# A change to a kernel

A Trainium2 kernel in Tile. Each change is traced through the code before it is run; then its result is given, and at the end why.

## The inputs

From the reference program:

~~~python
D_MODEL = 1024
BATCH = 1
SEQ = 2048
DEPTH = 1
HEAD_DIM = 64
A_HEADS = D_MODEL // 128
B_HEADS = D_MODEL // 256
C_HEADS = D_MODEL // 256
A_DIM = A_HEADS * HEAD_DIM
B_DIM = B_HEADS * HEAD_DIM
C_DIM = C_HEADS * HEAD_DIM
D_MIX = A_DIM + B_DIM + C_DIM
IN_SPLITS = (A_DIM, A_DIM, A_DIM, A_HEADS, 2 * B_DIM, B_DIM, B_HEADS, B_HEADS, B_DIM, C_DIM, C_DIM, C_DIM, C_DIM)
IN_WIDTH = 3 * A_DIM + A_HEADS + 4 * B_DIM + 2 * B_HEADS + 4 * C_DIM
Q_BLOCK = 128
MLSTM_CHUNK = 64
HGRN_CHUNK = 16
MLSTM_CONV = 4
FFN_CONV = 3
D_FF = ((8 * D_MODEL // 3 + 255) // 256) * 256
EPS = 1e-6
kernel_name = "hymba_fox_mlstm_hgrn2_trunk"
_drawn_inputs = setup_inputs
def setup_inputs(seed: int = 0) -> dict:
    key = jax.random.key(seed)
    ks = jax.random.split(key, 16)
    f32 = jnp.float32
    nrm = lambda k, shape, s: jax.random.normal(k, shape, f32) * s
    gate_offsets = jnp.concatenate([
        jnp.zeros((3 * A_DIM,), f32), jnp.linspace(1.0, 4.0, A_HEADS, dtype=f32),
        jnp.zeros((3 * B_DIM + B_HEADS,), f32), jnp.linspace(3.0, 6.0, B_HEADS, dtype=f32),
        jnp.zeros((B_DIM + 4 * C_DIM,), f32)])
    return {
        "x": nrm(ks[0], (BATCH, SEQ, D_MODEL), 1.0),
        "lb_logits": nrm(ks[1], (DEPTH, C_DIM), 0.5),
        "norm_mix_g": 1.0 + nrm(ks[2], (DEPTH, D_MODEL), 0.02),
        "w_in": nrm(ks[3], (DEPTH, D_MODEL, IN_WIDTH), D_MODEL ** -0.5),
        "b_in": nrm(ks[4], (DEPTH, IN_WIDTH), 0.02) + gate_offsets,
        "a_q_g": 1.0 + nrm(ks[5], (DEPTH, HEAD_DIM), 0.02),
        "a_k_g": 1.0 + nrm(ks[6], (DEPTH, HEAD_DIM), 0.02),
        "b_conv_w": nrm(ks[7], (DEPTH, MLSTM_CONV, 2 * B_DIM), MLSTM_CONV ** -0.5),
        "out_g": 1.0 + nrm(ks[8], (DEPTH, D_MIX), 0.02),
        "w_out": nrm(ks[9], (DEPTH, D_MIX, D_MODEL), D_MIX ** -0.5),
        "norm_ffn_g": 1.0 + nrm(ks[10], (DEPTH, D_MODEL), 0.02),
        "w_up": nrm(ks[11], (DEPTH, D_MODEL, 2 * D_FF), D_MODEL ** -0.5),
        "ffn_conv_w": nrm(ks[12], (DEPTH, FFN_CONV, 2 * D_FF), FFN_CONV ** -0.5),
        "ffn_conv_b": nrm(ks[13], (DEPTH, 2 * D_FF), 0.02),
        "w_down": nrm(ks[14], (DEPTH, D_FF, D_MODEL), D_FF ** -0.5),
    }
def setup_inputs(seed=0):
    import zlib
    import numpy as np
    out = dict(_drawn_inputs(seed))
    spreads = {}
    factors = {'a_q_g': 5.271, 'a_k_g': 5.204, 'out_g': 4.353, 'norm_ffn_g': 4.767, 'ffn_conv_b': 4.729}
    for name, (base, spread) in spreads.items():
        noise = np.random.default_rng([zlib.crc32(name.encode()), seed]).standard_normal(out[name].shape)
        drawn = base * np.exp(spread * noise) if base else spread * noise
        out[name] = __import__('jax').numpy.asarray(drawn.astype(out[name].dtype))
    for name, factor in factors.items():
        out[name] = (out[name] * factor).astype(out[name].dtype)
    return out
~~~

## The kernel

This version passes the check below. Parts that the changes do not touch are left out, as marked.

~~~python
from contextlib import ExitStack
import numpy as np
import concourse.bass as bass
import concourse.tile as tile
from concourse import mybir
from concourse._compat import with_exitstack
F32 = mybir.dt.float32
F32R = mybir.dt.float32r
BF16 = mybir.dt.bfloat16
U8 = mybir.dt.uint8
I32 = mybir.dt.int32
AF = mybir.ActivationFunctionType
ALU = mybir.AluOpType
AX = mybir.AxisListType
PSUM = bass.MemoryType.PSUM
DRAM = bass.MemoryType.DRAM
P = 128
T = 2048
D = 1024
DT = D // P
HD = 64
AH = 8
BH = 4
CH = 4
DFF = 2816
NP = DFF // P
BLK = 512
NBLK = T // BLK
HALF = 1024
EPS = 1e-6
NEG = -1e30
SB, PVB, PFB, SKEW, VB = 2, 1, 4, 2, 2
RZ, RA = 1.8, 2
LEAD0, LEAD = 6, 20
OFF_AQ, OFF_AK, OFF_AV, OFF_AF = 0, 512, 1024, 1536
OFF_BQK, OFF_BV, OFF_BI, OFF_BF, OFF_BO = 1544, 2056, 2312, 2316, 2320
OFF_CQ, OFF_CF, OFF_CI, OFF_CG = 2576, 2832, 3088, 3344
def shape_consts():
    i = np.arange(P)
    ident = np.eye(P, dtype=np.float32)
    mnat = np.where(i[None, :] > i[:, None], np.float32(NEG), np.float32(0)).astype(np.float32)
    mtr = np.where(i[None, :] < i[:, None], np.float32(NEG), np.float32(0)).astype(np.float32)
    s, t = i[:, None], i[None, :]
    masks = []
    h = 1
    while h < P:
        masks.append((s // (2 * h) == t // (2 * h)) & ((s // h) % 2 == 0) & ((t // h) % 2 == 1))
        h *= 2
    cmask = np.stack(masks, 0).astype(np.float32)
    selm = np.zeros((2 * BH, BH, P), np.float32)
    sel2 = np.zeros((BH, 2, P), np.float32)
    for h in range(BH):
        selm[BH + h, h, :] = 1.0
        sel2[h, h // 2, (h % 2) * HD : (h % 2 + 1) * HD] = 1.0
    return {
        "ident": ident,
        "mnat": mnat,
        "mtr": mtr,
        "cmask": cmask,
        "selm": selm,
        "sel2": sel2,
    }
class K:
    def __init__(self, ctx, tc, a, out):
        self.ctx, self.tc, self.nc, self.a, self.out = ctx, tc, tc.nc, a, out
        self.n = 0
    def nm(self, s):
        self.n += 1
        return f"{s}_{self.n}"
    def t(self, pool, shape, dt=F32, tag=None, bufs=None):
        kw = {} if bufs is None else {"bufs": bufs}
        return pool.tile(list(shape), dt, tag=tag, name=self.nm(tag), **kw)
def rms_scale(k, pool, out, ss, n, epsf, tag):
    nc = k.nc
    shp = list(ss.shape)
    ms = k.t(pool, shp, tag=tag + "m")
    h = k.t(pool, shp, tag=tag + "h")
    u = k.t(pool, shp, tag=tag + "u")
    nc.vector.tensor_scalar(out=ms, in0=ss, scalar1=1.0 / n, scalar2=EPS * epsf, op0=ALU.mult, op1=ALU.add)
    nc.vector.tensor_scalar(out=h, in0=ms, scalar1=-0.5, scalar2=None, op0=ALU.mult)
    nc.vector.tensor_scalar(
        out=out.bitcast(I32), in0=ms.bitcast(I32), scalar1=-0.5, scalar2=float(0x5F3759DF), op0=ALU.mult, op1=ALU.add
    )
    for _ in range(3):
        nc.vector.tensor_tensor(u, out, out, op=ALU.mult)
        nc.vector.tensor_tensor(u, u, h, op=ALU.mult)
        nc.vector.scalar_tensor_tensor(out, u, 1.5, out, op0=ALU.add, op1=ALU.mult)
def norm_to_T(k, pool, psum, ptag, x, gb, hi, lo, tok, xn=None):
    nc = k.nc
    ss = k.t(pool, [P, 1], tag="nss")
    if xn is None:
        xn = k.t(pool, [P, D], tag="xn")
        junk = xn
    else:
        junk = k.t(pool, [P, D], BF16, tag="z", bufs=3)
    nc.scalar.activation(junk, x, AF.Square, accum_out=ss)
    rstd = k.t(pool, [P, 1], tag="nrs")
    rms_scale(k, pool, rstd, ss, D, 1.0, "n")
    nc.vector.scalar_tensor_tensor(xn, x, rstd, gb, op0=ALU.mult, op1=ALU.mult)
    for q in range(2):
        ps = k.t(psum, [P, 4, P], tag=ptag, bufs=2)
        for j in range(4):
            dt = 4 * q + j
            nc.tensor.transpose(ps[:, j, :], xn[:, dt * P : (dt + 1) * P], k.ident)
        h = hi[:, 4 * q : 4 * q + 4, tok : tok + P]
        nc.scalar.activation(h, ps, AF.Copy)
        nc.vector.tensor_tensor(lo[:, 4 * q : 4 * q + 4, tok : tok + P], ps, h.bitcast(F32), op=ALU.subtract)
def load_split(k, wp, src, tag="w", n=2):
    nc = k.nc
    width = src.shape[1]
    hi = k.t(wp, [P, DT, width], F32R, tag=tag + "hi")
    lo = k.t(wp, [P, DT, width], F32R, tag=tag + "lo")
    for q in range(0, DT, n):
        raw = k.t(wp, [P, n, width], tag=tag + "raw")
        nc.sync.dma_start(raw, src[q * P : (q + n) * P, :].rearrange("(dt p) c -> p dt c", p=P))
        h = hi[:, q : q + n, :]
        nc.scalar.activation(h, raw, AF.Copy)
        nc.gpsimd.tensor_tensor(lo[:, q : q + n, :], raw, h.bitcast(F32), op=ALU.subtract)
    return hi, lo
def mm3(nc, out, lhs, rhs, n, lsl, rsl):
    for i in range(n):
        for j, (a, b) in enumerate(((0, 0), (0, 1), (1, 0))):
            nc.tensor.matmul(out, lsl(lhs[a], i), rsl(rhs[b], i), start=(i == 0 and j == 0), stop=(i == n - 1 and j == 2))
def z_norm(k, hf, pz, wp, psum, spare=()):
    hts = []
    for b in range(2):
        hi = k.t(pz, [P, DT, BLK], F32R, tag="hhi")
        lo = k.t(pz, [P, DT, BLK], F32R, tag="hlo")
        for tt in range(4):
            t0 = hf * HALF + b * BLK + tt * P
            xp, tag, bufs = ((wp, "wraw", 2), *spare)[(4 * b + tt) % (1 + len(spare))]
            x = k.t(xp, [P, D], tag=tag, bufs=bufs)
            k.nc.sync.dma_start(x, k.a["x"][0, t0 : t0 + P, :])
            norm_to_T(k, pz, psum, "t", x, k.gmix, hi, lo, tt * P, xn=x)
        hts.append((hi, lo))
    return hts
def z_groups(k, hf, hts, pz, wp, psum):
    nc = k.nc
    w_in, b_in = k.a["w_in"][0], k.a["b_in"][0]
    def nat_mm(ps, w, b, tt):
        mm3(nc, ps, hts[b], w, DT, lambda x, i: x[:, i, tt * P : (tt + 1) * P], lambda x, i: x[:, i, :])
    def ct_group(off, dst, r0, c):
        w = load_split(k, wp, w_in[:, off : off + 256], n=4)
        for b in range(2):
            for ct in range(2):
                ps = k.t(psum, [P, BLK], tag="w")
                mm3(nc, ps, w, hts[b], DT, lambda x, i: x[:, i, ct * P : (ct + 1) * P], lambda x, i: x[:, i, :])
                st = k.t(pz, [P, BLK], tag="z", bufs=3)
                nc.scalar.activation(st, ps, AF.Identity, bias=k.col[:, c + ct : c + ct + 1])
                t0 = hf * HALF + b * BLK
                nc.sync.dma_start(dst[r0 + ct * P : r0 + (ct + 1) * P, t0 : t0 + BLK], st)
                yield ct == 1
# ... lines 153 to 230 left out
    for i in order:
        for end in groups[i]:
            yield
            if end:
                break
def qk_norm_T(k, pz, psum, z, kind, g, t0):
    nc = k.nc
    hi = k.t(pz, [P, 2, 2 * P], F32R, tag="h", bufs=3)
# ... lines 239 to 245 left out
    nc.gpsimd.tensor_tensor(z8, z8, rstd.unsqueeze(2).broadcast_to([P, 8, HD]), op=ALU.mult)
    gcol = k.gq if kind == "q" else k.gk
    dhi, dlo = (k.s_qh, k.s_ql) if kind == "q" else (k.s_kh, k.s_kl)
    ps = k.t(psum, [P, 2, 2 * P], tag="t", bufs=2)
# ... lines 250 to 257 left out
    nc.scalar.activation(hi, ps, AF.Copy, scale=gcol)
    nc.vector.scalar_tensor_tensor(lo, ps, gcol, hi.bitcast(F32), op0=ALU.mult, op1=ALU.subtract)
    for dst, src in ((dhi, hi), (dlo, lo)):
# ... lines 261 to 263 left out
def log_sigmoid(k, lf, z):
    nc = k.nc
    n = z.shape[0]
    nc.vector.scalar_tensor_tensor(lf, z, -1.0, z, op0=ALU.mult, op1=ALU.max)
    nc.scalar.activation(lf, lf, AF.Tanh, scale=0.5)
    nc.scalar.activation(lf, lf, AF.Ln, scale=0.5, bias=k.half[0:n])
    nc.vector.scalar_tensor_tensor(lf, z, 0.0, lf, op0=ALU.min, op1=ALU.add)
def gates_a(k, pz, pr, blk):
    nc = k.nc
    A = slice(0, AH)
    def g(n, dt=F32):
        return k.t(pz, [P, BLK], dt, tag=f"g{n}", bufs=1)
    z, lf, cs, fc, fl = g(0), g(1), g(2), g(3, F32R), g(4, F32R)
# ... lines 277 to 285 left out
def gates_b(k, pz, pr, blk):
    nc = k.nc
    G, F = slice(0, 4), slice(32, 36)
    def g(n, dt=F32):
        return k.t(pz, [P, BLK], dt, tag=f"g{n}", bufs=1)
    def ch4(x):
        return x.rearrange("p (c l) -> p c l", l=P)
# ... lines 293 to 325 left out
def phase_b(k, blk, pb, psum):
    nc = k.nc
    t0 = blk * BLK
# ... lines 329 to 372 left out
        cs = slice(c * P, (c + 1) * P)
# ... lines 374 to 390 left out
        ps = [k.t(psum, [P, 2, P], tag="b") for _ in range(2)]
# ... lines 392 to 443 left out
    finish_heads(k, pb, num, r, gate, 1.0, t0, 512)
def finish_heads(k, pb, num, r, gate, epsf, t0, col):
    nc = k.nc
    sq = k.t(pb, [P, 16, HD], tag="p4", bufs=2)
    nc.scalar.activation(sq, num, AF.Square)
    ss = k.t(pb, [P, 16], tag="f_ss")
    nc.vector.tensor_reduce(ss, sq, axis=AX.X, op=ALU.add)
    if r is not None:
        nc.vector.tensor_tensor(ss, ss, r, op=ALU.mult)
        nc.vector.tensor_tensor(ss, ss, r, op=ALU.mult)
    s = k.t(pb, [P, 16], tag="f_s")
    rms_scale(k, pb, s, ss, HD, epsf, "f")
    if r is not None:
        nc.vector.tensor_tensor(s, s, r, op=ALU.mult)
    nc.vector.tensor_tensor(sq, num, s.unsqueeze(2).broadcast_to([P, 16, HD]), op=ALU.mult)
    nc.gpsimd.tensor_tensor(sq, sq, gate.rearrange("p c (h d) -> p (c h) d", d=HD), op=ALU.mult)
    nc.sync.dma_start(
        k.s_y[t0 // BLK][:, col : col + 256].rearrange("(tt p) c -> p tt c", p=P),
        sq.rearrange("p (c h) d -> p c (h d)", h=4),
    )
def phase_c(k, blk, pb, psum):
    nc = k.nc
    t0 = blk * BLK
    v = k.t(pb, [P, 4, 256], tag="v", bufs=VB)
    nc.sync.dma_start(v, k.s_n[t0 : t0 + BLK, 512:768].rearrange("(tt p) c -> p tt c", p=P))
    oc = k.t(pb, [P, 4, 2, 2, HD], tag="nd")
    for j in range(2):
        zq = k.t(pb, [P, BLK], tag="ld", bufs=2)
        nc.sync.dma_start(zq, k.s_c[j * P : (j + 1) * P, t0 : t0 + BLK])
        th = k.t(pb, [P, BLK], tag="ld", bufs=2)
        nc.sync.dma_start(th, k.s_c[256 + j * P : 256 + (j + 1) * P, t0 : t0 + BLK])
        nc.scalar.activation(th, th, AF.Tanh, scale=0.5)
        kk = k.t(pb, [P, BLK], tag="c", bufs=4)
        nc.vector.tensor_scalar(
            out=kk, in0=th, scalar1=k.lbn[:, j : j + 1], scalar2=k.lbb[:, j : j + 1], op0=ALU.mult, op1=ALU.add
        )
        tot = k.t(pb, [P, BLK], tag="c", bufs=4)
        nc.vector.tensor_scalar(
            out=tot, in0=th, scalar1=k.lbb[:, j : j + 1], scalar2=k.lba[:, j : j + 1], op0=ALU.mult, op1=ALU.add
        )
        q = k.t(pb, [P, BLK], tag="c", bufs=4)
        nc.scalar.activation(q, zq, AF.Tanh, scale=0.5)
        nc.vector.scalar_tensor_tensor(q, q, 1.0, zq, op0=ALU.add, op1=ALU.mult)
        att = [k.t(pb, [P, 4, P], tag="att", bufs=2) for i in range(2)]
        def level(lv):
            for i in range(2):
                r = slice(i * HD, (i + 1) * HD)
                ps = k.t(psum, [P, 4, P], tag="b")
                for c in range(4):
                    cs = slice(c * P, (c + 1) * P)
                    nc.tensor.matmul(ps[:, c, :], kk[r, cs], q[r, cs], start=True, stop=True)
                if lv < 0:
                    nc.vector.tensor_tensor(att[i], ps, k.cdiag.unsqueeze(1).broadcast_to([P, 4, P]), op=ALU.mult)
                else:
                    nc.vector.copy_predicated(att[i], k.cmask[:, lv, :].unsqueeze(1).broadcast_to([P, 4, P]), ps)
        level(-1)
        yield
        nc.vector.tensor_tensor(q, q, tot, op=ALU.mult)
        h, lv = 1, 0
        while h < P:
            level(lv)
            yield
            nb = BLK // (2 * h)
            t2 = tot.rearrange("p (n two) -> p n two", two=2)
            q3 = q.rearrange("p (n two h) -> p n two h", two=2, h=h)
            k3 = kk.rearrange("p (n two h) -> p n two h", two=2, h=h)
            nc.vector.tensor_tensor(
                q3[:, :, 1, :], q3[:, :, 1, :], t2[:, :, 0:1].broadcast_to([P, nb, h]), op=ALU.mult
            )
            nc.vector.tensor_tensor(
                k3[:, :, 0, :], k3[:, :, 0, :], t2[:, :, 1:2].broadcast_to([P, nb, h]), op=ALU.mult
            )
            nt = k.t(pb, [P, nb], tag=f"c_t{1 + lv % 2}")
            nc.vector.tensor_tensor(nt, t2[:, :, 0], t2[:, :, 1], op=ALU.mult)
            tot = nt
            h *= 2
            lv += 1
        for c in range(4):
            yield
            cs = slice(c * P, (c + 1) * P)
            po = [k.t(psum, [P, HD], tag="b") for _ in range(2)]
            for i in range(2):
                vh = v[:, c, (2 * j + i) * HD : (2 * j + i + 1) * HD]
                nc.tensor.matmul(po[i], att[i][:, c, :], vh, start=True, stop=False)
            for i in range(2):
                r = slice(i * HD, (i + 1) * HD)
                nc.tensor.matmul(po[i], q[r, cs], k.cstate[r, j, :], start=False, stop=True)
            for i in range(2):
                nc.scalar.activation(oc[:, c, j, i], po[i], AF.Copy)
            pk = k.t(psum, [P, P], tag="b")
            nc.tensor.transpose(pk, kk[:, cs], k.ident)
            kn = k.t(pb, [P, P], tag="c_kn")
            nc.scalar.activation(kn, pk, AF.Copy)
            pu = k.t(psum, [P, P], tag="b")
            nc.tensor.matmul(pu, kn, v[:, c, j * P : (j + 1) * P], start=True, stop=True)
            for i in range(2):
                r = slice(i * HD, (i + 1) * HD)
                nc.vector.scalar_tensor_tensor(
                    k.cstate[r, j, :],
# ... lines 543 to 548 left out
    gate = k.t(pb, [P, 4, 256], tag="p4", bufs=2)
    for c in range(0, 4, 2):
        gz = k.t(pb, [P, 2, 256], tag="ld", bufs=2)
        gc = gate[:, c : c + 2, :]
        nc.sync.dma_start(gz, k.s_n[t0 + c * P : t0 + (c + 2) * P, 768:1024].rearrange("(tt p) c -> p tt c", p=P))
        nc.scalar.activation(gc, gz, AF.Tanh, scale=0.5)
        nc.vector.scalar_tensor_tensor(gc, gc, 1.0, gz, op0=ALU.add, op1=ALU.mult)
    nc.gpsimd.tensor_tensor(gate, gate, k.gbc[:, 256:512].unsqueeze(1).broadcast_to([P, 4, 256]), op=ALU.mult)
    finish_heads(k, pb, oc.rearrange("p c j i d -> p (c j i) d"), None, gate, 4.0, t0, 768)
def att_prep(k, h, pa, psum, st):
    nc = k.nc
    r = slice(h * HD, (h + 1) * HD)
    QA, KA, QB, KB = (k.t(pa, [P, T], F32R, tag=t) for t in ("QA", "KA", "QB", "KB"))
    V = k.t(pa, [P, 16, 130], F32R, tag="V")
    st.update(QA=QA, KA=KA, QB=QB, KB=KB, V=V, h=h, o=None)
    def ld(dst, src):
        nc.sync.dma_start(dst.bitcast(F32), src)
    ld(QB[0:64], k.s_qh[r])
    ld(KB[0:64], k.s_kh[r])
    ld(QB[64:66], k.s_one[0:2])
    ld(KB[64:66], k.s_fc[h])
    ld(KB[66:67], k.s_one[2:3])
    ld(QA[0:64], k.s_qh[r])
    ld(QA[64:128], k.s_ql[r])
    ld(KA[0:64], k.s_kl[r])
    ld(KA[64:128], k.s_kh[r])
    ld(V, k.s_v[:, h, :].rearrange("(jt p) c -> p jt c", p=P))
    for qb in range(4):
        mx = k.t(pa, [P, 4, 4], tag="mx")
        if qb < 3:
            nc.vector.memset(mx, NEG)
        for i in range(4):
            q0 = qb * BLK + i * P
            for kb in range(qb + 1):
                last = kb == qb
                n = P * (i + 1) if last else BLK
                nn = max(n, 256)
                ps = k.t(psum, [P, BLK], tag="m", bufs=2)
                nc.tensor.matmul(
                    ps[:, 0:nn], QB[0:66, q0 : q0 + P], KB[0:66, kb * BLK : kb * BLK + nn], start=True, stop=not last
                )
                if last:
                    nc.tensor.matmul(ps[:, n - P : n], k.identb, k.mnat, start=False, stop=True)
                nc.vector.tensor_reduce(mx[:, i, kb : kb + 1], ps[:, 0:n], axis=AX.X, op=ALU.max)
                if i < 3 or not last:
                    yield
        m4 = k.t(pa, [P, 4], tag="m4")
        nc.vector.tensor_reduce(m4, mx, axis=AX.X, op=ALU.max)
        pm = k.t(psum, [4, P], tag="m", bufs=2)
        nc.tensor.transpose(pm, m4, k.ident)
        mr = k.t(pa, [4, P], F32R, tag="mr")
        nc.vector.tensor_copy(mr, pm)
        nc.sync.dma_start(
            QB[66:67, qb * BLK : (qb + 1) * BLK].bitcast(F32).rearrange("o (i q) -> o i q", q=P), mr.bitcast(F32)
        )
        yield
def att_scores(k, st, pa, psum, qb, j):
    nc = k.nc
    QA, KA, QB, KB = (st[x] for x in ("QA", "KA", "QB", "KB"))
    js = slice(j * P, (j + 1) * P)
    d = max(j - 4 * qb, 0)
    c0 = min(d * P, 256)
    q0 = d * P
    qs = slice(qb * BLK + c0, (qb + 1) * BLK)
    ps = k.t(psum, [P, BLK], tag="s", bufs=SB)
    nc.tensor.matmul(ps[:, c0:], KB[0:67, js], QB[0:67, qs], start=True, stop=False)
    nc.tensor.matmul(ps[:, c0:], KA[:, js], QA[:, qs], start=False, stop=j < 4 * qb)
    if j >= 4 * qb:
        nc.tensor.matmul(ps[:, q0 : q0 + P], k.identb, k.mtr, start=False, stop=d < 3)
        if d == 3:
            nc.tensor.matmul(ps[:, c0:q0], k.identb, k.allneg, start=False, stop=True)
    pf = k.t(pa, [P, BLK], tag="pf", bufs=PFB)
    nc.scalar.activation(pf[:, c0:], ps[:, c0:], AF.Exp)
    ph = k.t(pa, [P, BLK], F32R, tag="ph", bufs=PFB)
    if j % 2:
        nc.vector.tensor_copy(ph[:, c0:], pf[:, c0:])
    else:
        nc.scalar.activation(ph[:, c0:], pf[:, c0:], AF.Copy)
    pl = k.t(pa, [P, BLK], F32R, tag="pl", bufs=PFB)
    eng = nc.vector if j % 3 == 2 else nc.gpsimd
    eng.tensor_tensor(pl[:, c0:], pf[:, c0:], ph[:, c0:].bitcast(F32), op=ALU.subtract)
    return c0, ph, pl
def att_values(k, st, pa, psum, qb, j, c0, ph, pl):
    nc = k.nc
    V = st["V"]
    if j == 0:
        st["po"] = k.t(psum, [65, BLK], tag="pv", bufs=PVB)
        if qb == 0:
            st["o"] = k.t(pa, [P, 16, 65], tag="ao")
    po, o = st["po"], st["o"]
    nj = 4 * qb + 4
    nc.tensor.matmul(po[:, c0:], V[:, j, 0:65], ph[:, c0:], start=j == 0, stop=False)
    nc.tensor.matmul(po[0:64, c0:], V[:, j, 65:129], ph[:, c0:], start=False, stop=False)
    nc.tensor.matmul(po[:, c0:], V[:, j, 0:65], pl[:, c0:], start=False, stop=j == nj - 1)
    if j < nj - 1:
        return
    oT = k.t(pa, [65, BLK], tag="oT", bufs=1)
    nc.scalar.activation(oT, po, AF.Copy)
    pt = k.t(psum, [P, 4, 65], tag="m", bufs=2)
    for tt in range(4):
        nc.tensor.transpose(pt[:, tt, :], oT[:, tt * P : (tt + 1) * P], k.ident[0:65, 0:65])
    nc.vector.tensor_copy(o[:, 4 * qb : 4 * qb + 4, :], pt)
    if st["h"] == AH - 1:
        att_finish(k, st["h"], pa, o, 4 * qb, 4)
    elif qb == 3:
        att_finish(k, st["h"], pa, o, 0, 16)
def att_finish(k, h, pa, o, t0, n):
    nc = k.nc
    o = o[:, t0 : t0 + n, :]
    r = slice(h * HD, (h + 1) * HD)
    num = o[:, :, 0:64]
    rl = k.t(pa, [P, n], tag="rl")
    nc.vector.reciprocal(rl, o[:, :, 64])
    sq = k.t(pa, [P, n, HD], tag="asq", bufs=1)
    nc.scalar.activation(sq, num, AF.Square)
    ss = k.t(pa, [P, n], tag="ass")
    nc.vector.tensor_reduce(ss, sq, axis=AX.X, op=ALU.add)
    nc.vector.tensor_tensor(ss, ss, rl, op=ALU.mult)
    nc.vector.tensor_tensor(ss, ss, rl, op=ALU.mult)
    s = k.t(pa, [P, n], tag="as")
    rms_scale(k, pa, s, ss, HD, 1.0, "a")
    nc.vector.tensor_tensor(s, s, rl, op=ALU.mult)
    nc.vector.tensor_tensor(sq, num, s.unsqueeze(2).broadcast_to([P, n, HD]), op=ALU.mult)
    nc.gpsimd.tensor_tensor(sq, sq, k.ga[:, r].unsqueeze(1).broadcast_to([P, n, HD]), op=ALU.mult)
    for i in range(0, n, 4):
        nc.sync.dma_start(
            k.s_y[(t0 + i) // 4][:, h * HD : (h + 1) * HD].rearrange("(tt p) d -> p tt d", p=P), sq[:, i : i + 4, :]
        )
def attention(k, pa, psum):
    sts = [{} for _ in range(AH)]
    def preps():
        for h in range(AH):
            yield from att_prep(k, h, pa, psum, sts[h])
    prep = preps()
    for _ in range(LEAD0):
        next(prep)
        yield
    lead, pend = LEAD0, []
    for st in sts:
        for qb in range(4):
            for j in range(4 * qb + 4):
                pend.append((st, pa, psum, qb, j, *att_scores(k, st, pa, psum, qb, j)))
                if len(pend) > SKEW:
                    att_values(k, *pend.pop(0))
                for _ in range(2 if lead < LEAD else 1):
                    next(prep, None)
                    lead += 1
                lead -= 1
                yield
    for x in pend:
        att_values(k, *x)
    yield
def w_out_load(k, pw):
    nc = k.nc
    whi = k.t(pw, [P, DT, D], F32R, tag="wohi")
    wlo = k.t(pw, [P, DT, D], F32R, tag="wolo")
    for ct in range(DT):
        raw = k.t(pw, [P, D], tag="woraw")
        nc.sync.dma_start(raw, k.a["w_out"][0, ct * P : (ct + 1) * P, :])
        nc.scalar.activation(whi[:, ct, :], raw, AF.Copy)
        nc.gpsimd.tensor_tensor(wlo[:, ct, :], raw, whi[:, ct, :].bitcast(F32), op=ALU.subtract)
    return whi, wlo
def phase_out(k, w, po, psum):
    nc, a = k.nc, k.a
    order = list(range(8, 16)) + list(range(8))
    def load(i):
        y = k.t(po, [P, D], tag="yin")
        nc.sync.dma_start(y, k.s_y[i // 4][i % 4 * P : (i % 4 + 1) * P, :])
        nc.sync.dma_start(k.x2[:, i % 8, :], a["x"][0, i * P : (i + 1) * P, :])
        yh = k.t(po, [P, DT, P], F32R, tag="yh")
        yl = k.t(po, [P, DT, P], F32R, tag="yl")
        for q in range(2):
            ps = k.t(psum, [P, 4, P], tag="ty")
            for j in range(4):
                ct = 4 * q + j
                nc.tensor.transpose(ps[:, j, :], y[:, ct * P : (ct + 1) * P], k.ident)
            qs = slice(4 * q, 4 * q + 4)
            nc.scalar.activation(yh[:, qs, :], ps, AF.Copy)
            nc.vector.tensor_tensor(yl[:, qs, :], ps, yh[:, qs, :].bitcast(F32), op=ALU.subtract)
        return yh, yl
    def norm(i):
        j = i % 8
        norm_to_T(k, po, psum, "tn", k.x2[:, j, :], k.gffn, k.h2hi, k.h2lo, j * P)
        if i >= 8:
            ts = slice(j * P, (j + 1) * P)
            nc.sync.dma_start(k.s_x2[ts, :], k.x2[:, j, :])
            nc.sync.dma_start(k.s_hh[:, :, ts], k.h2hi[:, :, ts].bitcast(F32))
            nc.sync.dma_start(k.s_hl[:, :, ts], k.h2lo[:, :, ts].bitcast(F32))
    y = load(order[0])
    for n, i in enumerate(order):
        ynext = load(order[n + 1]) if n + 1 < len(order) else None
        x2 = k.x2[:, i % 8, :]
        for m in range(2):
            ps = k.t(psum, [P, BLK], tag="w", bufs=4)
            ns = slice(m * BLK, (m + 1) * BLK)
            mm3(nc, ps, y, w, DT, lambda v, c: v[:, c, :], lambda v, c: v[:, c, ns])
            nc.vector.tensor_tensor(x2[:, ns], ps, x2[:, ns], op=ALU.add)
        if n > 0:
            norm(order[n - 1])
        y = ynext
    norm(order[-1])
def ffn_half(k, hf, wp, gp, psum):
    nc, a = k.nc, k.a
    w_up, w_down = a["w_up"][0], a["w_down"][0]
    GRP = 2
    def up_tile(ct):
        w = load_split(k, wp, w_up[:, ct * P : (ct + 1) * P], tag="u", n=4)
        ps = k.t(psum, [P, HALF], tag="u")
        for n in range(2):
            ns = slice(n * BLK, (n + 1) * BLK)
            for dt in range(DT):
                for j, (x, y) in enumerate(((w[0], k.h2hi), (w[0], k.h2lo), (w[1], k.h2hi))):
                    nc.tensor.matmul(
                        ps[:, ns], x[:, dt, :], y[:, dt, ns], start=(dt == 0 and j == 0), stop=(dt == DT - 1 and j == 2)
                    )
        def cw(j):
            return k.fcol[:, j, ct : ct + 1]
        u = k.t(gp, [P, HALF], tag="u")
        nc.scalar.activation(u, ps, AF.Identity, scale=cw(2), bias=cw(3))
        nc.vector.scalar_tensor_tensor(u[:, 1:], ps[:, :-1], cw(1), u[:, 1:], op0=ALU.mult, op1=ALU.add)
        nc.vector.scalar_tensor_tensor(u[:, 2:], ps[:, :-2], cw(0), u[:, 2:], op0=ALU.mult, op1=ALU.add)
        if hf == 0:
            nc.scalar.activation(k.halo[:, ct, :], ps[:, HALF - 2 :], AF.Copy)
        else:
            ha = k.halo[:, ct, :]
            nc.vector.scalar_tensor_tensor(u[:, 0:2], ha, cw(0), u[:, 0:2], op0=ALU.mult, op1=ALU.add)
            nc.vector.scalar_tensor_tensor(u[:, 0:1], ha[:, 1:2], cw(1), u[:, 0:1], op0=ALU.mult, op1=ALU.add)
        return u
    def pair(p):
        ug = up_tile(p)
        nc.scalar.activation(ug, ug, AF.Silu)
        uu = up_tile(NP + p)
        nc.vector.tensor_tensor(uu, ug, uu, op=ALU.mult)
        gh = k.t(gp, [P, HALF], F32R, tag="gh")
        gl = k.t(gp, [P, HALF], F32R, tag="gl")
        nc.scalar.activation(gh, uu, AF.Copy)
        nc.gpsimd.tensor_tensor(gl, uu, gh.bitcast(F32), op=ALU.subtract)
        raw = k.t(wp, [P, D], tag="draw", bufs=1)
        nc.sync.dma_start(raw, w_down[p * P : (p + 1) * P, :])
        dh = k.t(wp, [P, D], F32R, tag="dh")
        dl = k.t(wp, [P, D], F32R, tag="dl")
        nc.scalar.activation(dh, raw, AF.Copy)
        nc.vector.tensor_tensor(dl, raw, dh.bitcast(F32), op=ALU.subtract)
        return gh, gl, dh, dl
    def down(group, last):
        for i in range(8):
            ts = slice(i * P, (i + 1) * P)
            ps = k.t(psum, [P, D], tag="d")
            for m, (gh, gl, dh, dl) in enumerate(group):
                for j, (x, y) in enumerate(((gh, dh), (gh, dl), (gl, dh))):
                    for n in range(2):
                        ns = slice(n * BLK, (n + 1) * BLK)
                        nc.tensor.matmul(
                            ps[:, ns], x[:, ts], y[:, ns], start=(m == 0 and j == 0), stop=(m == len(group) - 1 and j == 2)
                        )
            nc.vector.tensor_tensor(k.x2[:, i, :], k.x2[:, i, :], ps, op=ALU.add)
            if last:
                t0 = hf * HALF + i * P
                nc.sync.dma_start(k.out[0, t0 : t0 + P, :], k.x2[:, i, :])
    pend, group = None, []
    for p in range(NP):
        group.append(pair(p))
        if pend is not None:
            down(pend, False)
            pend = None
        if len(group) == GRP:
            pend, group = group, []
    down(pend, True)
def tile_trunk(tc, a, out, stop=None):
    with ExitStack() as ctx:
        _trunk(ctx, tc, a, out, stop)
def merge(main, side, rate):
    due = 0.0
    for _ in main:
        due += rate
        while due >= 1.0:
            due -= 1.0
            if next(side, side) is side:
                break
def _trunk(ctx, tc, a, out, stop):
    nc = tc.nc
    k = K(ctx, tc, a, out)
    def pool(stack, name, bufs, **kw):
        if kw.get("space") is not DRAM:
            kw["reuse_waits"] = "tile"
        return stack.enter_context(tc.tile_pool(name=name, bufs=bufs, **kw))
    dp = pool(ctx, "scratch", 1, space=DRAM)
    for name, shape in (
        ("s_qh", [512, T]),
        ("s_ql", [512, T]),
        ("s_kh", [512, T]),
        ("s_kl", [512, T]),
        ("s_v", [T, AH, 130]),
        ("s_fc", [AH, 2, T]),
        ("s_bqk", [512, T]),
        ("s_c", [512, T]),
        ("s_n", [T, 1024]),
        ("s_rows", [NBLK, P, BLK]),
        ("s_x2", [HALF, 1024]),
        ("s_hh", [P, DT, HALF]),
        ("s_hl", [P, DT, HALF]),
        ("s_one", [3, T]),
    ):
        setattr(k, name, dp.tile(shape, F32, tag=name, name=name))
    k.s_y = [dp.tile([BLK, 1024], F32, tag=f"s_y{b}", name=f"s_y{b}") for b in range(NBLK)]
    cp = pool(ctx, "const", 1)
    k.ident = cp.tile([P, P], F32, tag="ident", name="ident")
    nc.sync.dma_start(k.ident, a["ident"])
    k.halo = cp.tile([P, 2 * NP, 2], F32, tag="halo", name="halo")
    k.fcol = cp.tile([P, 4, 2 * NP], F32, tag="fcol", name="fcol")
    with ExitStack() as mix:
        cm = pool(mix, "cmix", 1)
        def mconst(name, shape, dt=F32, src=None):
            t = cm.tile(list(shape), dt, tag=name, name=name)
            if src is not None:
                nc.gpsimd.dma_start(t, src)
            return t
        bc = ExitStack()
        pb = pool(bc, "bc", 1, side="right")
        psb = pool(bc, "psb", 3, space=PSUM, side="right")
        with ExitStack() as zs:
            pz = pool(zs, "z", 2)
            wp = pool(zs, "w", 2)
            psw = pool(zs, "psw", 3, space=PSUM)
            k.gmix = pz.tile([P, D], F32, tag="gmix", name="gmix", bufs=1)
            nc.sync.dma_start(k.gmix, a["norm_mix_g"][0:1, :].broadcast_to([P, D]))
            hts = z_norm(k, 0, pz, wp, psw, ((pb, "v", VB), (pb, "p4", 2)))
            consts(k, a, cp, mconst, pz, psw, cm)
            for _ in z_groups(k, 0, hts, pz, wp, psw):
                pass
            hts = z_norm(k, 1, pz, wp, psw)
            merge(z_groups(k, 1, hts, pz, wp, psw), mixers(k, (0, 1), pb, psb), RZ)
        with ExitStack() as at:
            pa = pool(at, "att", 2)
            psa = pool(at, "psa", SB, space=PSUM)
            k.ga = pa.tile([P, 512], F32, tag="ga", name="ga", bufs=1)
            nc.sync.dma_start(k.ga, a["out_g"][0:1, 0:512].broadcast_to([P, 512]))
            att = attention(k, pa, psa)
            for n, _ in enumerate(mixers(k, (2, 3), pb, psb)):
                for _ in range(RA):
                    next(att, None)
            bc.close()
            wo = ExitStack()
            w = w_out_load(k, pool(wo, "wo", 1, side="right"))
            for _ in att:
                pass
    fx = pool(ctx, "ffnx", 1)
    k.gffn = fx.tile([P, D], F32, tag="gffn", name="gffn")
    nc.sync.dma_start(k.gffn, a["norm_ffn_g"][0:1, :].broadcast_to([P, D]))
    k.x2 = fx.tile([P, 8, D], F32, tag="x2", name="x2")
    k.h2hi = fx.tile([P, DT, HALF], F32R, tag="h2hi", name="h2hi")
    k.h2lo = fx.tile([P, DT, HALF], F32R, tag="h2lo", name="h2lo")
    with ExitStack() as os_:
        po = pool(os_, "po", 2)
        pso = pool(os_, "pso", 2, space=PSUM)
        phase_out(k, w, po, pso)
    wo.close()
    with ExitStack() as fs:
        wp = pool(fs, "fw", 3)
        gp = pool(fs, "fg", 3)
        psf = pool(fs, "psf", 2, space=PSUM)
        for hf in range(2):
            if hf == 1:
                for dt in range(DT):
                    nc.sync.dma_start(k.h2hi[:, dt, :].bitcast(F32), k.s_hh[:, dt, :])
                    nc.sync.dma_start(k.h2lo[:, dt, :].bitcast(F32), k.s_hl[:, dt, :])
                for i in range(8):
                    nc.sync.dma_start(k.x2[:, i, :], k.s_x2[i * P : (i + 1) * P, :])
            ffn_half(k, hf, wp, gp, psf)
def mixers(k, blks, pb, psum):
    for b in blks:
        yield from phase_b(k, b, pb, psum)
        yield from phase_c(k, b, pb, psum)
def consts(k, a, cp, mconst, pz, psum, cm):
    nc = k.nc
    def cast(dst, src):
        raw = cm.tile([P, P], F32, tag="craw", name=k.nm("craw"))
        nc.gpsimd.dma_start(raw, src)
        nc.vector.tensor_copy(dst, raw)
    k.identb = mconst("identb", [P, P], BF16)
    k.mnat = mconst("mnat", [P, P], BF16)
    k.mtr = mconst("mtr", [P, P], BF16)
    k.allneg = mconst("allneg", [P, P], BF16)
    k.cmask = mconst("cmask", [P, 7, P], U8)
    nc.vector.tensor_copy(k.identb, k.ident)
    cast(k.mnat, a["mnat"])
    cast(k.mtr, a["mtr"])
    nc.vector.memset(k.allneg, NEG)
    for i in range(7):
        cast(k.cmask[:, i, :], a["cmask"][i])
    k.cdiag = k.ident
    k.selm = mconst("selm", [2 * BH, BH, P], F32, a["selm"])
    k.sel2 = mconst("sel2", [BH, 2, P], F32, a["sel2"])
    k.gbc = mconst("gbc", [P, 512], F32, a["out_g"][0:1, 512:1024].broadcast_to([P, 512]))
    nc.vector.tensor_scalar(out=k.gbc, in0=k.gbc, scalar1=0.5, scalar2=None, op0=ALU.mult)
    k.half = mconst("half", [P, 1])
    nc.vector.memset(k.half, 0.5)
    sc = mconst("scan", [36, BLK])
    k.scan1 = k.scanc = sc
    for r, v in ((2, -1.0), (1, 1.0), (0, 1.0)):
        nc.vector.memset(sc, v)
        for b in range(NBLK):
            nc.gpsimd.dma_start(k.s_one[r : r + 1, b * BLK : (b + 1) * BLK], sc[0:1])
    nc.vector.memset(sc.rearrange("p (c l) -> p c l", l=P)[32:36, :, 0:1], 0.0)
    k.carry = mconst("carry", [AH, 3])
    nc.vector.memset(k.carry, 0.0)
    nc.vector.memset(k.carry[:, 2:3], NEG)
    k.bstate = mconst("bstate", [P, 2, 65])
    nc.vector.memset(k.bstate, 0.0)
    k.cstate = mconst("cstate", [P, 2, HD])
    nc.vector.memset(k.cstate, 0.0)
    b_in = a["b_in"][0]
    pk = k.t(pz, [28, P], tag="pk", bufs=1)
    def row(r, src):
        nc.gpsimd.dma_start(pk[r : r + src.shape[0] // P, :], src.rearrange("(c p) -> c p", p=P))
    row(0, b_in[OFF_BQK : OFF_BQK + 512])
    row(4, b_in[OFF_CQ : OFF_CQ + 512])
# ... lines 966 to 968 left out
    for r, g in ((26, a["a_q_g"]), (27, a["a_k_g"])):
        for i in range(2):
            nc.gpsimd.dma_start(pk[r : r + 1, i * HD : (i + 1) * HD], g)
    k.col = mconst("col", [P, 28])
    ps = k.t(psum, [P, 28], tag="t", bufs=2)
    nc.tensor.transpose(ps, pk, k.ident[0:28, 0:28])
# ... lines 975 to 978 left out
    for i, src in enumerate((a["ffn_conv_w"][0, 0], a["ffn_conv_w"][0, 1], a["ffn_conv_w"][0, 2], a["ffn_conv_b"][0])):
        fr = k.t(pz, [2 * NP, P], tag="fr", bufs=1)
        nc.gpsimd.dma_start(fr, src.rearrange("(c p) -> c p", p=P))
        ps = k.t(psum, [P, 2 * NP], tag="t", bufs=2)
# ... lines 983 to 996 left out
_INS = [
# ... lines 998 to 1000 left out
def kernel(**inputs):
# ... lines 1002 to 1004 left out
    src = {n: np.ascontiguousarray(inputs[n]) for n in _INS}
    src.update(shape_consts())
    arrays, a = {}, {}
    for n, v in src.items():
        arrays[f"in_{n}_dram"] = v
        a[n] = nc.dram_tensor(f"in_{n}_dram", v.shape, mybir.dt.from_np(v.dtype), kind="ExternalInput").ap()
    out = nc.dram_tensor("out_0_dram", (1, T, D), F32, kind="ExternalOutput").ap()
# ... lines 1012 to 1016 left out
~~~

## The check

Each version is built for the chip and then run in the instruction-level simulator with its race detector on. The run must end, and the outputs must be finite and agree with the reference within bounds. A version can fail by a data race, a semaphore race, a deadlock, NaN or inf, wrong values, a read of memory that it has not written, or a refusal by the build. The simulator fills memory that was never written with NaN and refuses most reads of bytes that still belong to an earlier tile. Tile gives a tile its slot at its first write; tiles of one tag take their slots in the order in which the code first writes them, while other ready work may be reordered; a deadlock over slots is found when the kernel is built.

## Change 1, to the kernel above

~~~diff
--- before.py
+++ after.py
@@ -1,4 +1,5 @@
 from contextlib import ExitStack
+from itertools import chain
 import numpy as np
 import concourse.bass as bass
 import concourse.tile as tile
@@ -30,8 +31,9 @@
 EPS = 1e-6
 NEG = -1e30
 SB, PVB, PFB, SKEW, VB = 2, 1, 4, 2, 2
-RZ, RA = 1.8, 2
+RZ, RA = 1.5, 2
 LEAD0, LEAD = 6, 20
+PHM, PLM = 3, 5
 OFF_AQ, OFF_AK, OFF_AV, OFF_AF = 0, 512, 1024, 1536
 OFF_BQK, OFF_BV, OFF_BI, OFF_BF, OFF_BO = 1544, 2056, 2312, 2316, 2320
 OFF_CQ, OFF_CF, OFF_CI, OFF_CG = 2576, 2832, 3088, 3344
@@ -44,9 +46,10 @@
     masks = []
     h = 1
     while h < P:
-        masks.append((s // (2 * h) == t // (2 * h)) & ((s // h) % 2 == 0) & ((t // h) % 2 == 1))
+        m = (s // (2 * h) == t // (2 * h)) & ((s // h) % 2 == 0)
+        masks.append(m[:, (i // h) % 2 == 1])
         h *= 2
-    cmask = np.stack(masks, 0).astype(np.float32)
+    cmask = np.concatenate(masks, 1).astype(np.float32)
     selm = np.zeros((2 * BH, BH, P), np.float32)
     sel2 = np.zeros((BH, 2, P), np.float32)
     for h in range(BH):
@@ -485,18 +488,32 @@
         nc.scalar.activation(q, zq, AF.Tanh, scale=0.5)
         nc.vector.scalar_tensor_tensor(q, q, 1.0, zq, op0=ALU.add, op1=ALU.mult)
         att = [k.t(pb, [P, 4, P], tag="att", bufs=2) for i in range(2)]
-        def level(lv):
+        def diagonal():
             for i in range(2):
                 r = slice(i * HD, (i + 1) * HD)
                 ps = k.t(psum, [P, 4, P], tag="b")
                 for c in range(4):
                     cs = slice(c * P, (c + 1) * P)
                     nc.tensor.matmul(ps[:, c, :], kk[r, cs], q[r, cs], start=True, stop=True)
-                if lv < 0:
-                    nc.vector.tensor_tensor(att[i], ps, k.cdiag.unsqueeze(1).broadcast_to([P, 4, P]), op=ALU.mult)
-                else:
-                    nc.vector.copy_predicated(att[i], k.cmask[:, lv, :].unsqueeze(1).broadcast_to([P, 4, P]), ps)
-        level(-1)
+                nc.vector.tensor_tensor(att[i], ps, k.ident.unsqueeze(1).broadcast_to([P, 4, P]), op=ALU.mult)
+        def level(lv):
+            h = 1 << lv
+            def second(x):
+                return x.rearrange("p (n two h) -> p n two h", two=2, h=h)[:, :, 1, :]
+            for i in range(2):
+                r = slice(i * HD, (i + 1) * HD)
+                ps = k.t(psum, [P, 4, HD], tag="b")
+                for c in range(4):
+                    cs = slice(c * P, (c + 1) * P)
+                    nc.tensor.matmul(
+                        ps[:, c, :].rearrange("p (n h) -> p n h", h=h), kk[r, cs], second(q[r, cs]), start=True, stop=True
+                    )
+                nc.vector.copy_predicated(
+                    att[i].rearrange("p c (n two h) -> p c n two h", two=2, h=h)[:, :, :, 1, :],
+                    k.cmask[:, lv, :].rearrange("p (n h) -> p n h", h=h).unsqueeze(1).broadcast_to([P, 4, HD // h, h]),
+                    ps.rearrange("p c (n h) -> p c n h", h=h),
+                )
+        diagonal()
         yield
         nc.vector.tensor_tensor(q, q, tot, op=ALU.mult)
         h, lv = 1, 0
@@ -555,11 +572,14 @@
         nc.vector.scalar_tensor_tensor(gc, gc, 1.0, gz, op0=ALU.add, op1=ALU.mult)
     nc.gpsimd.tensor_tensor(gate, gate, k.gbc[:, 256:512].unsqueeze(1).broadcast_to([P, 4, 256]), op=ALU.mult)
     finish_heads(k, pb, oc.rearrange("p c j i d -> p (c j i) d"), None, gate, 4.0, t0, 768)
+def qb_order(h):
+    return (2, 3, 0, 1) if h == AH - 1 else (0, 1, 2, 3)
 def att_prep(k, h, pa, psum, st):
     nc = k.nc
     r = slice(h * HD, (h + 1) * HD)
-    QA, KA, QB, KB = (k.t(pa, [P, T], F32R, tag=t) for t in ("QA", "KA", "QB", "KB"))
-    V = k.t(pa, [P, 16, 130], F32R, tag="V")
+    ph = k.pah[h % 2]
+    QA, KA, QB, KB = (k.t(ph, [P, T], F32R, tag=t) for t in ("QA", "KA", "QB", "KB"))
+    V = k.t(ph, [P, 16, 130], F32R, tag="V")
     st.update(QA=QA, KA=KA, QB=QB, KB=KB, V=V, h=h, o=None)
     def ld(dst, src):
         nc.sync.dma_start(dst.bitcast(F32), src)
@@ -573,7 +593,7 @@
     ld(KA[0:64], k.s_kl[r])
     ld(KA[64:128], k.s_kh[r])
     ld(V, k.s_v[:, h, :].rearrange("(jt p) c -> p jt c", p=P))
-    for qb in range(4):
+    for qb in qb_order(h):
         mx = k.t(pa, [P, 4, 4], tag="mx")
         if qb < 3:
             nc.vector.memset(mx, NEG)
@@ -620,12 +640,12 @@
     pf = k.t(pa, [P, BLK], tag="pf", bufs=PFB)
     nc.scalar.activation(pf[:, c0:], ps[:, c0:], AF.Exp)
     ph = k.t(pa, [P, BLK], F32R, tag="ph", bufs=PFB)
-    if j % 2:
+    if j % PHM == PHM - 1:
         nc.vector.tensor_copy(ph[:, c0:], pf[:, c0:])
     else:
         nc.scalar.activation(ph[:, c0:], pf[:, c0:], AF.Copy)
     pl = k.t(pa, [P, BLK], F32R, tag="pl", bufs=PFB)
-    eng = nc.vector if j % 3 == 2 else nc.gpsimd
+    eng = nc.vector if j % PLM == PLM - 1 else nc.gpsimd
     eng.tensor_tensor(pl[:, c0:], pf[:, c0:], ph[:, c0:].bitcast(F32), op=ALU.subtract)
     return c0, ph, pl
 def att_values(k, st, pa, psum, qb, j, c0, ph, pl):
@@ -633,7 +653,7 @@
     V = st["V"]
     if j == 0:
         st["po"] = k.t(psum, [65, BLK], tag="pv", bufs=PVB)
-        if qb == 0:
+        if st["o"] is None:
             st["o"] = k.t(pa, [P, 16, 65], tag="ao")
     po, o = st["po"], st["o"]
     nj = 4 * qb + 4
@@ -684,8 +704,8 @@
         next(prep)
         yield
     lead, pend = LEAD0, []
-    for st in sts:
-        for qb in range(4):
+    for h, st in enumerate(sts):
+        for qb in qb_order(h):
             for j in range(4 * qb + 4):
                 pend.append((st, pa, psum, qb, j, *att_scores(k, st, pa, psum, qb, j)))
                 if len(pend) > SKEW:
@@ -708,17 +728,17 @@
         nc.scalar.activation(whi[:, ct, :], raw, AF.Copy)
         nc.gpsimd.tensor_tensor(wlo[:, ct, :], raw, whi[:, ct, :].bitcast(F32), op=ALU.subtract)
     return whi, wlo
-def phase_out(k, w, po, psum):
+def phase_out(k, w, py, psy, po, psum):
     nc, a = k.nc, k.a
     order = list(range(8, 16)) + list(range(8))
     def load(i):
-        y = k.t(po, [P, D], tag="yin")
+        y = k.t(py, [P, D], tag="yin")
         nc.sync.dma_start(y, k.s_y[i // 4][i % 4 * P : (i % 4 + 1) * P, :])
-        nc.sync.dma_start(k.x2[:, i % 8, :], a["x"][0, i * P : (i + 1) * P, :])
-        yh = k.t(po, [P, DT, P], F32R, tag="yh")
-        yl = k.t(po, [P, DT, P], F32R, tag="yl")
+        nc.sync.dma_start(k.x2[i % 8], a["x"][0, i * P : (i + 1) * P, :])
+        yh = k.t(py, [P, DT, P], F32R, tag="yh")
+        yl = k.t(py, [P, DT, P], F32R, tag="yl")
         for q in range(2):
-            ps = k.t(psum, [P, 4, P], tag="ty")
+            ps = k.t((psy, psum)[q], [P, 4, P], tag="ty", bufs=1)
             for j in range(4):
                 ct = 4 * q + j
                 nc.tensor.transpose(ps[:, j, :], y[:, ct * P : (ct + 1) * P], k.ident)
@@ -728,18 +748,18 @@
         return yh, yl
     def norm(i):
         j = i % 8
-        norm_to_T(k, po, psum, "tn", k.x2[:, j, :], k.gffn, k.h2hi, k.h2lo, j * P)
+        norm_to_T(k, po, psum, "tn", k.x2[j], k.gffn, k.h2hi, k.h2lo, j * P)
         if i >= 8:
             ts = slice(j * P, (j + 1) * P)
-            nc.sync.dma_start(k.s_x2[ts, :], k.x2[:, j, :])
+            nc.sync.dma_start(k.s_x2[ts, :], k.x2[j])
             nc.sync.dma_start(k.s_hh[:, :, ts], k.h2hi[:, :, ts].bitcast(F32))
             nc.sync.dma_start(k.s_hl[:, :, ts], k.h2lo[:, :, ts].bitcast(F32))
     y = load(order[0])
     for n, i in enumerate(order):
         ynext = load(order[n + 1]) if n + 1 < len(order) else None
-        x2 = k.x2[:, i % 8, :]
+        x2 = k.x2[i % 8]
         for m in range(2):
-            ps = k.t(psum, [P, BLK], tag="w", bufs=4)
+            ps = k.t((psy, psum)[n % 2], [P, BLK], tag="w", bufs=2)
             ns = slice(m * BLK, (m + 1) * BLK)
             mm3(nc, ps, y, w, DT, lambda v, c: v[:, c, :], lambda v, c: v[:, c, ns])
             nc.vector.tensor_tensor(x2[:, ns], ps, x2[:, ns], op=ALU.add)
@@ -801,10 +821,10 @@
                         nc.tensor.matmul(
                             ps[:, ns], x[:, ts], y[:, ns], start=(m == 0 and j == 0), stop=(m == len(group) - 1 and j == 2)
                         )
-            nc.vector.tensor_tensor(k.x2[:, i, :], k.x2[:, i, :], ps, op=ALU.add)
+            nc.vector.tensor_tensor(k.x2[i], k.x2[i], ps, op=ALU.add)
             if last:
                 t0 = hf * HALF + i * P
-                nc.sync.dma_start(k.out[0, t0 : t0 + P, :], k.x2[:, i, :])
+                nc.sync.dma_start(k.out[0, t0 : t0 + P, :], k.x2[i])
     pend, group = None, []
     for p in range(NP):
         group.append(pair(p))
@@ -877,14 +897,16 @@
             for _ in z_groups(k, 0, hts, pz, wp, psw):
                 pass
             hts = z_norm(k, 1, pz, wp, psw)
-            merge(z_groups(k, 1, hts, pz, wp, psw), mixers(k, (0, 1), pb, psb), RZ)
+            mix01 = mixers(k, (0, 1), pb, psb)
+            merge(z_groups(k, 1, hts, pz, wp, psw), mix01, RZ)
         with ExitStack() as at:
             pa = pool(at, "att", 2)
+            k.pah = [pool(at, f"att{i}", 1) for i in (1, 0)][::-1]
             psa = pool(at, "psa", SB, space=PSUM)
             k.ga = pa.tile([P, 512], F32, tag="ga", name="ga", bufs=1)
             nc.sync.dma_start(k.ga, a["out_g"][0:1, 0:512].broadcast_to([P, 512]))
             att = attention(k, pa, psa)
-            for n, _ in enumerate(mixers(k, (2, 3), pb, psb)):
+            for _ in chain(mix01, mixers(k, (2, 3), pb, psb)):
                 for _ in range(RA):
                     next(att, None)
             bc.close()
@@ -892,16 +914,18 @@
             w = w_out_load(k, pool(wo, "wo", 1, side="right"))
             for _ in att:
                 pass
+    py = pool(wo, "y", 2, side="right")
+    psy = pool(wo, "psy", 1, space=PSUM, side="right")
     fx = pool(ctx, "ffnx", 1)
     k.gffn = fx.tile([P, D], F32, tag="gffn", name="gffn")
     nc.sync.dma_start(k.gffn, a["norm_ffn_g"][0:1, :].broadcast_to([P, D]))
-    k.x2 = fx.tile([P, 8, D], F32, tag="x2", name="x2")
+    k.x2 = [fx.tile([P, D], F32, tag=f"x2_{i}", name=f"x2_{i}") for i in range(8)]
     k.h2hi = fx.tile([P, DT, HALF], F32R, tag="h2hi", name="h2hi")
     k.h2lo = fx.tile([P, DT, HALF], F32R, tag="h2lo", name="h2lo")
     with ExitStack() as os_:
         po = pool(os_, "po", 2)
         pso = pool(os_, "pso", 2, space=PSUM)
-        phase_out(k, w, po, pso)
+        phase_out(k, w, py, psy, po, pso)
     wo.close()
     with ExitStack() as fs:
         wp = pool(fs, "fw", 3)
@@ -913,7 +937,7 @@
                     nc.sync.dma_start(k.h2hi[:, dt, :].bitcast(F32), k.s_hh[:, dt, :])
                     nc.sync.dma_start(k.h2lo[:, dt, :].bitcast(F32), k.s_hl[:, dt, :])
                 for i in range(8):
-                    nc.sync.dma_start(k.x2[:, i, :], k.s_x2[i * P : (i + 1) * P, :])
+                    nc.sync.dma_start(k.x2[i], k.s_x2[i * P : (i + 1) * P, :])
             ffn_half(k, hf, wp, gp, psf)
 def mixers(k, blks, pb, psum):
     for b in blks:
@@ -922,21 +946,20 @@
 def consts(k, a, cp, mconst, pz, psum, cm):
     nc = k.nc
     def cast(dst, src):
-        raw = cm.tile([P, P], F32, tag="craw", name=k.nm("craw"))
+        raw = cm.tile([P, P], F32, tag="craw", name=k.nm("craw"))[:, 0 : src.shape[1]]
         nc.gpsimd.dma_start(raw, src)
         nc.vector.tensor_copy(dst, raw)
     k.identb = mconst("identb", [P, P], BF16)
     k.mnat = mconst("mnat", [P, P], BF16)
     k.mtr = mconst("mtr", [P, P], BF16)
     k.allneg = mconst("allneg", [P, P], BF16)
-    k.cmask = mconst("cmask", [P, 7, P], U8)
+    k.cmask = mconst("cmask", [P, 7, HD], U8)
     nc.vector.tensor_copy(k.identb, k.ident)
     cast(k.mnat, a["mnat"])
     cast(k.mtr, a["mtr"])
     nc.vector.memset(k.allneg, NEG)
     for i in range(7):
-        cast(k.cmask[:, i, :], a["cmask"][i])
-    k.cdiag = k.ident
+        cast(k.cmask[:, i, :], a["cmask"][:, i * HD : (i + 1) * HD])
     k.selm = mconst("selm", [2 * BH, BH, P], F32, a["selm"])
     k.sel2 = mconst("sel2", [BH, 2, P], F32, a["sel2"])
     k.gbc = mconst("gbc", [P, 512], F32, a["out_g"][0:1, 512:1024].broadcast_to([P, 512]))
~~~

### Trace

**1. The hunks in order.**
- `chain` is imported; `RZ` goes from 1.8 to 1.5; `PHM, PLM = 3, 5` are new.
- `cmask` keeps 64 columns per level and becomes [128, 448].
- `phase_c` gains `diagonal()`, and `level(lv)` works on second halves: PSUM tile [P,4,64] of tag "b", strided `att`.
- `qb_order` makes the last head run 2,3,0,1 in `att_prep` and `attention`.
- QA, KA, QB, KB and V move to `k.pah[h % 2]`, two pools of one buffer.
- The engine choice for `ph` and `pl` changes; "ao" is allocated on `st["o"] is None`.
- `phase_out` takes `py` and `psy`; "ty" is split by q, "w" by n % 2.
- `k.x2` becomes eight tiles.
- `mix01` is kept and finished in the attention loop.
- `cast` slices `raw`; `k.cmask` is [P,7,HD]; `k.cdiag` goes.

**2. Mask columns.** Do the 64 kept columns match the reads? `m[:, (i // h) % 2 == 1]` keeps t = 2hn + h + e in ascending order, at index nh + e. For h=1: t = 1,3,…,127. For h=8: t = 8..15, 24..31, and so on. For h=64: t = 64..127. Each gives 64, and 7·64 = 448. `second(x)` takes `[:, :, 1, :]` of (n two h), which is the same t at index (n, e). The mask view "p (n h)" agrees. The removed condition on t is the selection itself. Indices match at every level.

**3. Mask load.** `cast` with `a["cmask"][:, i * HD : (i + 1) * HD]` has `src.shape[1]` = 64, so raw[:, 0:64] is written by the DMA and exactly those columns are copied to `k.cmask[:, i, :]`. For `mnat` and `mtr` the width is 128. The single "craw" slot turns over in code order, each copy before the next load. No unwritten column is read.

**4. The matmuls in `level`.** Per c, lhsT is `kk[r, cs]` [64,128] and rhs is [64, 64/h, h]; out is ps[:, c, :] viewed the same way. Both operands start at partition 0 or 64. The output tile is 4·64·4 = 1024 bytes, inside one bank. Each `start=True` clears bits over the bank; could that spoil an earlier c? No group accumulates, and the Trainium skill's PSUM page says that only bits are cleared, not data. All 256 columns are written before the copy reads them.

**5. `copy_predicated`.** Destination: [P,4,64/h,h], strides 128, 2h, 1. Mask: strides 0, h, 1. Data: 64, h, 1. Is the rank legal? Partition plus three free dims fits the 4-D tensor layout, and fits three step/count pairs if the instruction has 3-D patterns. The Trainium skill does not give this opcode's own layout, so a small doubt remains. On values: previously the predicate was zero for every first-half t, so the skipped elements are those never copied. `diagonal()` writes all [P,4,P] of `att[i]` first, so later reads of unmasked entries find zero. At the last level, h=64, n=1, the view is att[:, c, 64:128]. The data is in PSUM and the mask in SBUF, so there is one PSUM input, on VectorE. Its local `h = 1 << lv` equals the loop's h.

**6. Decay order.** `level(lv)` still runs before q3 and k3 are scaled by t2, and q is multiplied by `tot` after `diagonal()`. Unchanged. `k.ident` is loaded in `_trunk` and was what `k.cdiag` named. Another use of `k.cdiag` in left-out lines cannot be seen.

**7. Prep lead with the new order.** Does a score read QB row 66 before its DMA is issued? Prep yields 4(qb+1) per qb: 40 per head, the same as the scores. Head 0: six preps before step 0, four needed; at step 4, 14 against 12; at step 12, 30 against 24; at step 24, 44 against 40. The lead settles at 20. Head 7, order 2,3,0,1: at its step 0 the prep is at 20, qb 2 needs 12; at step 12 it is at 32, qb 3 needs 28; at step 28 all 40 are done. Every row is written before its reader. `mx` for qb 3 is filled by kb 0..3 for all i without memset; qb 0, 1 and 2 get the memset.

**8. Values for head 7.** `st["o"]` starts as None from `st.update(... o=None)`; that update runs before values begin. At qb=2, j=0 the "ao" tile is allocated, and later qbs keep it. Each qb ends in `att_finish(..., 4 * qb, 4)`, which reads only columns just copied and stores to `s_y[qb]`. `pend` keeps order, so `st["po"]` changes only after the old qb's last j.

**9. `k.pah`.** With one buffer per pool, head h+2 needs head h finished. Prep of h+2 begins about step 20 of head h+1's scores, and head h's last value comes two steps into h+1. All reads precede the new write in code, so no cycle over slots. Sizes: 4·8192 + 8320 = 41088 bytes per pool, twice; equal to the old two buffers.

**10. `ph`/`pl`.** j%3==2 gives VectorE, j%5==4 gives VectorE; both read SBUF tiles. GpSimd touches no PSUM. Legal.

**11. `mix01`.** The break in `merge` leaves only the inner loop, and an unfinished generator survives. `chain(mix01, mixers(2,3))` finishes blocks 0 and 1 before 2, so `bstate` and `cstate` stay sequential. pb and psb stay open until `bc.close()`. Does the rest of `mix01` need z tiles? The printed reads in `phase_c` are DRAM scratch, const and cmix tiles, pb and psb; part of `phase_b` is unseen, but blocks 2 and 3 already ran it after z closed. PSUM there: psb 3 + m 2 + s 2 + pv 1 = 8 banks.

**12. Output phase.** psy: ty 1 + w 2 = 3. pso: ty 1 + w 2 + tn 2 = 5. Sum 8 banks. SBUF: the 24 KiB of yin, yh, yl leaves po for y; the total stands. `ExitStack` closes psy, y, wo in reverse order. In `load`, one "ty" slot per pool is freed by the copy and subtract before the next load's transposes; yh and yl have two buffers for n and n+1. No deadlock.

**13. `k.x2`.** Tags x2_0..x2_7 total 32 KiB as before. `load(0)` at n=7 rewrites x2[0] after norm(8) at n=1 emitted its read and its store to `s_x2`. At hf=1, x2[i] is reloaded after `down` stored it to `out`; Tile orders these per tile. Every printed use is converted, in `phase_out`, `down` and the reload.

**14. Weighing.** No fault was found. The riskiest new access is the strided `copy_predicated` into `att`; `masks.append(m[:, (i // h) % 2 == 1])` with `[:, :, :, 1, :]` closes its indexing, and `diagonal()` its initialization. The remaining risk is a build rule on that instruction's rank, or an unseen use of a removed name. The forecast is a pass.

Verdict before the run: it passes the check (chance of passing: 86 in 100).

### Result

The version passed the check.

## Why change 1 passed

A near version produced NaN or inf:

~~~text
NonfiniteError: s_y0_71 has 32768 nan elements, 25%
~~~

From that version to this one:

~~~diff
--- before.py
+++ after.py
@@ -1,3 +1,4 @@
 from contextlib import ExitStack
+from itertools import chain
 import numpy as np
 import concourse.bass as bass
@@ -31,5 +32,5 @@
 NEG = -1e30
 SB, PVB, PFB, SKEW, VB = 2, 1, 4, 2, 2
-RZ, RA = 0.6, 2
+RZ, RA = 1.5, 2
 LEAD0, LEAD = 6, 20
 PHM, PLM = 3, 5
@@ -897,5 +898,6 @@
                 pass
             hts = z_norm(k, 1, pz, wp, psw)
-            merge(z_groups(k, 1, hts, pz, wp, psw), mixers(k, (0, 1), pb, psb), RZ)
+            mix01 = mixers(k, (0, 1), pb, psb)
+            merge(z_groups(k, 1, hts, pz, wp, psw), mix01, RZ)
         with ExitStack() as at:
             pa = pool(at, "att", 2)
@@ -905,5 +907,5 @@
             nc.sync.dma_start(k.ga, a["out_g"][0:1, 0:512].broadcast_to([P, 512]))
             att = attention(k, pa, psa)
-            for n, _ in enumerate(mixers(k, (2, 3), pb, psb)):
+            for _ in chain(mix01, mixers(k, (2, 3), pb, psb)):
                 for _ in range(RA):
                     next(att, None)
~~~

The easiest place to break was the drain of the mixers for blocks 0 and 1. `merge` takes side steps only while `z_groups` yields. When `main` ends, an unfinished side generator stops where it is. Lowering `RZ` from 1.8 to 1.5 makes that more likely. The version keeps the generator as `mix01`, and `for _ in chain(mix01, mixers(k, (2, 3), pb, psb)):` runs any remainder before blocks 2 and 3. That also keeps `k.cstate` in sequence.

The near version had `RZ` = 0.6, passed an anonymous `mixers(k, (0, 1), pb, psb)` and later ran only blocks 2 and 3. Its message gives 32768 NaN, 25%, so the read covered 131072 elements. That equals 128 rows by 1024 columns, as `load` reads from `k.s_y[0]`. The missing part is 256 columns per row, the width of one `finish_heads` store. `phase_b` runs before `phase_c`, so the missing store is likely the one at column 768 of block 0. The rule that memory never written is filled with NaN is the simulator's; that a dropped generator emits nothing more comes from the code. Whether `mix01` still had steps left at 1.5 is not printed, since the group yields are left out; the chain covers both cases.

On a chip. No chip run of this version is shown, and a pass in the simulator leaves that open.

The trace in hindsight. The forecast was right. Step 11 decided it: an unfinished generator survives `merge`, and the chain finishes blocks 0 and 1 before block 2. It did not state the consequence of dropping it, unwritten columns of `s_y`. Step 14 ranked `copy_predicated` as the riskiest access instead.

Step 5 is false in "later reads of unmasked entries find zero": `diagonal()` multiplies by `k.ident`, so the 128 diagonal entries of each chunk hold their scores, which no level mask selects.

The recounts in steps 7, 9, 11, 12 and 13 hold. The pass settles for the build and simulator the rank doubt of step 5 and the fear in step 6 of an unseen use of `k.cdiag`. Step 11 leaned partly on left-out lines of `phase_b`.

To carry over. When a change alters the rate at which a side generator is interleaved with a main one, check that some later line drains the side generator completely, before any work that continues its state and before its outputs are read.
